# A change to a kernel

A Trainium2 kernel in raw Bass. Each change is traced through the code before it is run; then its result is given, and at the end why.

## The inputs

From the reference program:

~~~python
D_MODEL = 1024
BATCH = 1
SEQ = 1024
DEPTH = 1
CHUNK = 64
PLE_DIM = 256
EPS = 1e-6
A_HEADS = 4
A_DK = 128
A_DV = 128
A_WIDTH = A_HEADS * A_DV
B_HEADS = 8
B_HD = 64
B_WIDTH = B_HEADS * B_HD
B_LEFT_CHUNKS = 8
B_BAND = (B_LEFT_CHUNKS + 1) * CHUNK
MAX_REL = 128
N_REL = 2 * MAX_REL + 1
D_FF = ((8 * D_MODEL // 3 + 255) // 256) * 256
IN_SIZES = (A_HEADS * A_DK, A_HEADS * A_DK, A_WIDTH, A_WIDTH,
            B_WIDTH, B_WIDTH, B_WIDTH,
            D_MODEL, D_MODEL)
D_IN = sum(IN_SIZES)
DEPTH_2 = 2
N_A = max(1, DEPTH_2 // 2)
N_B = DEPTH_2 - N_A
D_RNN = 1280
RNN_BLOCKS = 10
RNN_BW = D_RNN // RNN_BLOCKS
CONV_WIDTH = 4
LRU_C = 8.0
N_HEADS = 8
QK_NOPE = 128
QK_ROPE = 64
V_DIM = 128
KV_RANK = 256
Q_RANK = 384
ROPE_THETA = 10000.0
Q_BLOCK = 128
ATTN_SCALE = (QK_NOPE + QK_ROPE) ** -0.5
_drawn_inputs = setup_inputs
def setup_inputs(seed=0):
    out = dict(first_inputs(seed))
    for name, value in second_inputs(seed + 1).items():
        if name != "x":
            out[name + "_2"] = value
    return out
def setup_inputs(seed=0):
    import zlib
    import numpy as np
    out = dict(_drawn_inputs(seed))
    spreads = {}
    factors = {'norm_mix_g': 6.799,
     'hgrn_onorm_g': 8.0,
     'attn_qnorm_g': 8.0,
     'attn_knorm_g': 8.0,
     'attn_rel_bias': 6.69,
     'norm_ffn_g': 6.873,
     'norm_ple_g': 8.0,
     'norm_a_2': 6.205,
     'b_rg_2': 8.0,
     'b_ig_2': 8.0,
     'norm_kv_2': 8.0,
     'kv_norm_2': 8.0,
     'norm_b_2': 8.0,
     'q_norm_2': 8.0,
     'final_norm_2': 2.838}
    for name, (base, spread) in spreads.items():
        noise = np.random.default_rng([zlib.crc32(name.encode()), seed]).standard_normal(out[name].shape)
        drawn = base * np.exp(spread * noise) if base else spread * noise
        out[name] = __import__('jax').numpy.asarray(drawn.astype(out[name].dtype))
    for name, factor in factors.items():
        out[name] = (out[name] * factor).astype(out[name].dtype)
    return out
~~~

## The kernel

This version passes the check below. Parts that the changes do not touch are left out, as marked.

~~~python
import numpy as np
from contextlib import ExitStack
import concourse.bass as bass
from concourse import mybir
F32 = mybir.dt.float32
F32R = mybir.dt.float32r
ACT = mybir.ActivationFunctionType
ALU = mybir.AluOpType
AX = mybir.AxisListType
P = 128
D = 1024
S = 1024
HALF = 512
EPS = 1e-6
DC = D // P
A_HEADS = 4
HEADS_B = 8
HD_B = 64
D_FF = 2816
FF_GROUPS = (8, 8, 6)
RNN = 1280
RB = RNN // P
HEADS_C = 8
SCALE_C = float((128 + 64) ** -0.5)
NEG = -1e30
LEVELS = (64, 32, 16, 8, 4, 2, 1)
NT = S // P
G_MIX, G_FFN, G_PLE, G_A, G_KV, G_B, G_FIN = 0, 8, 16, 24, 32, 40, 48
V_ONORM, V_QN, V_KN = 56, 57, 58
V_CB, V_LAM, V_BR, V_BI, V_CW = 59, 69, 79, 89, 99
V_KVN, V_CQN, V_EPS, V_CFAR, V_ONE = 139, 141, 144, 145, 153
# ... lines 32 to 41 left out
STAGE = {}
# ... lines 43 to 53 left out
K_UNIT = STAGE["uqr0"][0]
UNITS = LOADS - 2
MM_PER_UNIT = 16
GH = 2
CG = GH * P
# ... lines 59 to 130 left out
def fused_kernel(nc, a):
    ctx = ExitStack()
    with ctx:
# ... lines 134 to 145 left out
        MISC = RING + 24576
# ... lines 147 to 153 left out
        derived = at("derived_vectors", [P, 80], MISC + 21504 + 640)
        stat = at("softmax_stats", [P, 16], MISC + 21504 + 960)
        def V(c, n=1):
            return vec[:, c:c + n]
        eps = V(V_EPS)
        qk_gains = derived[:, 41:49]
        latent_gains = derived[:, 74:77]
# ... lines 161 to 164 left out
        ps = ctx.enter_context(nc.psum_tensor("ps", [P, 8, HALF], F32))
# ... lines 166 to 187 left out
        hqk = at("hgrn_decayed_qk", [P, NT * CG], R(0, 24))
# ... lines 189 to 259 left out
        s_free = [sem(f"bank{b}_read") for b in range(4)]
# ... lines 261 to 268 left out
        s_ldone, s_vchain = sem("derived_constants"), sem("vector_chain")
# ... lines 270 to 292 left out
        s_ri, s_sg, s_ix, s_a, s_T, s_rs, s_rw = [sem(f"rnn_{n}") for n in ("products", "sigmoid", "ix", "a", "tanh", "sqrt", "chain")]
        s_yg, s_yh, s_yl = sem("rnn_y"), sem("rnn_y_high"), sem("rnn_y_low")
        s_xs5, s_xld5, s_cconst = sem("x_spilled_2"), sem("x_reloaded_2"), sem("mla_constants")
        s_c2, s_cs, s_crstd, s_cw, s_cwh, s_cwl = [sem(f"latent_{n}") for n in ("square", "sum", "rstd", "chain", "high", "low")]
        s_rot, s_kr, s_cg = sem("k_rotated"), sem("k_rope_chain"), sem("mla_gate_silu")
        s_rotq, s_rqe, s_qready = [sem(f"q_rope_{n}") for n in ("rotated", "chain", "ready")]
        s_pread, s_normed = sem("mla_projection_read"), sem("mla_probs_normed")
        s_krH, s_krL, s_qrH, s_qrL = [sem(f"{n}_rope_{part}") for n in "kq" for part in ("high", "low")]
# ... lines 301 to 333 left out
        def half_part(k):
            return slice(k * 4 * CG, (k + 1) * 4 * CG)
# ... lines 336 to 341 left out
        def weight_source(n, p):
            if p in (5, 6):
                return weight_sums_of(n)[:, 0 if p == 5 else 1]
            unit, half = {1: (0, 0), 2: (0, 1), 3: (0, 1), 7: (1, 0), 4: (1, 1)}[p]
# ... lines 346 to 451 left out
        def _(pool):
# ... lines 453 to 466 left out
            def level_difference(g, n):
# ... lines 468 to 472 left out
                size, part = LEVELS[n // 2], half_part(n % 2)
                b_ = hb[:, part].rearrange("p (n w) -> p n w", w=2 * size)
                nc.gpsimd.tensor_tensor(hd[:, part].rearrange("p (n w) -> p n w", w=2 * size), b_,
                                        b_[:, :, size - 1:size].broadcast_to([P, 4 * CG // (2 * size), 2 * size]), ALU.subtract).then_inc(s_lD, 1)
# ... lines 477 to 524 left out
            def changed_in_place(n):
                A11, A12, A21 = [weight_source(n, p) for p in (1, 2, 7)]
                pool.wait_ge(*weight_low.at(product_index(n, 2) + 1))
                weight_summed(A12, A12, weight_sums_of(n)[:, 1], ALU.add, 4 * n + 2)
# ... lines 529 to 557 left out
            nc.gpsimd.tensor_tensor(derived[0:1, 72:73], V(V_ONE)[0:1], V(V_ONE)[0:1], ALU.add).then_inc(s_wh, 2 * FF)
            pool.wait_ge(s_wh, FF_UNIT + 2 * FF)
            nc.gpsimd.tensor_tensor(derived[0:1, 72:73], V(V_ONE)[0:1], V(V_ONE)[0:1], ALU.add).then_inc(s_split, 2 * FF)
# ... lines 561 to 596 left out
        band = Attention("band", [(c, j, min(j + 1, 5)) for j in reversed(range(NT)) for c in range(4)], HD_B, 1.0, probs_b, probsT_b)
        s_sums, s_invT, s_inverse = sem("band_block_inverted"), sem("band_inverse_transposed"), sem("band_inverse_copied")
        mla = Attention("mla", [(h, j, j + 1) for h in range(8) for j in reversed(range(NT))], P, SCALE_C, probs_c, probsT_c)
# ... lines 600 to 607 left out
        def _(pe):
            def tile(stage, i, j, slot, width, column, chunks, rhs, first_wait=None, between=None, low_chunk=None):
# ... lines 610 to 612 left out
                def chunk(h, n, c, r, low_r=None):
                    low_r = r if low_r is None else low_r
                    bank, tok = bank_of(stage, j, h), half_of(h)
# ... lines 616 to 618 left out
                    nc.tensor.matmul(ps[:, bank], wH, rhs[0][:, r, tok], start=(n == 0), stop=False)
                    nc.tensor.matmul(ps[:, bank], wH, rhs[1][:, low_r, tok], start=False, stop=False)
                    last = nc.tensor.matmul(ps[:, bank], wL, rhs[0][:, r, tok], start=False, stop=last_chunk)
# ... lines 622 to 659 left out
            def projected(stage, t, h, first=0, last=DC):
                bank, tok, slot = projection_bank(stage, t, h), half_of(h), (STAGE[stage][0] + t) % 2
                if first == 0:
                    if h == 0:
                        pe.wait_ge(s_split, STAGE[stage][0] + t + 1)
                    if bank < 4:
                        await_at_least(pe, s_free[bank], use_of(stage, 0, t))
# ... lines 667 to 670 left out
                for c in range(first, last):
                    wH, wL = w_high[:, slot, c * P:(c + 1) * P], w_low[:, slot, c * P:(c + 1) * P]
                    nc.tensor.matmul(ps[:, bank], wH, h1H[:, c, tok], start=(c == 0), stop=False)
                    nc.tensor.matmul(ps[:, bank], wH, h1L[:, c, tok], start=False, stop=False)
                    done = nc.tensor.matmul(ps[:, bank], wL, h1H[:, c, tok], start=False, stop=(c == DC - 1))
# ... lines 676 to 694 left out
            for g in range(2):
                za = f"za{g}"
                zf, zi, zq = [z[g][w] for w in "fiq"]
                pe.wait_ge(s_hk, 2 * (g + 1))
                for t in (4, 5):
                    unit_read(za, t)
                await_at_least(pe, s_hrstd, 4 * g)
                await_at_least(pe, s_hst, (NT - 1) * g)
                await_at_least(pe, s_hOe, NT * g)
# ... lines 704 to 710 stand in the diff
                    unit_read(za, t)
                for b in range(4):
                    pe.wait_ge(s_lP, PLACED * g + b + 1)
                    for k in range(4):
                        k0 = (4 * b + k) * P
                        last = nc.tensor.transpose(ps[:, 4 + b, k * P:(k + 1) * P], zi[:, k0:k0 + P], ident[:])
                    last.then_inc(s_iT, 1)
                filler(g, 1)
                for m in range(LEVEL_STEPS):
                    pe.wait_ge(s_lQ, LEVEL_STEPS * g + m + 1)
                    bank, size = level_bank(m), LEVELS[m // 2]
                    if m < 4:
                        pe.wait_ge(s_iTe, 4 * g + m + 1)
                    else:
# ... lines 725 to 733 stand in the diff
                pe.wait_ge(s_lP, PLACED * (g + 1))
                for b in range(4):
                    pe.wait_ge(s_kd, 2 * g + b // 2 + 1)
                    for k in range(4):
                        k0 = (4 * b + k) * P
                        last = nc.tensor.transpose(ps[:, 4 + b, k * P:(k + 1) * P], k_end[:, k0:k0 + P], ident[:])
# ... lines 740 to 747 left out
                for c in range(NT):
                    if c < NT - 1:
                        await_at_least(pe, s_hst, (NT - 1) * g + c)
                        for h in range(GH):
                            k0 = (c * GH + h) * P
                            last = nc.tensor.matmul(ps[:, 4, h * P:(h + 1) * P], k_end[:, k0:k0 + P], zi[:, k0:k0 + P], start=True, stop=True)
# ... lines 754 to 758 left out
                    for h in range(GH):
                        k0 = (c * GH + h) * P
                        out = ps[:, 5, h * P:(h + 1) * P]
                        last = nc.tensor.matmul(out, zi[:, k0:k0 + P], attn[:, k0:k0 + P], start=True, stop=(c == 0))
                        if c:
                            last = nc.tensor.matmul(out, states[g][:, (c - 1) % 2, h * P:(h + 1) * P], hd[:, k0:k0 + P], start=False, stop=True)
# ... lines 765 to 770 left out
            def band_sums(c):
                if c == 0:
                    pe.wait_ge(s_ldone, 3)
# ... lines 774 to 794 left out
            for t in range(2):
                band_sums(6 + t)
                unit_of("gates1", t)
            for t in range(2):
                unit_read("gates1", t)
            pe.wait_ge(s_vt, NT)
            pe.wait_ge(s_ldone, 3)
            pe.wait_ge(s_bn, DC)
            def band_scores(p):
# ... lines 804 to 811 left out
                for bank, column, first, tiles in segments:
                    for e in range(2):
                        rows = slice(64 * e, 64 * e + 64)
                        last = nc.tensor.matmul(ps[:, 2 * e + bank, column:column + tiles * P], qk_b[rows, c, j * P:(j + 1) * P],
# ... lines 816 to 823 left out
            def band_filler(p, part=None):
                first, last = {None: (0, 4), 0: (0, 2), 1: (2, 4)}[part]
                projected("gates2", p // 4, p // 2 % 2, 4 * (p % 2) + first, 4 * (p % 2) + last)
            def band_values(p):
# ... lines 828 to 830 left out
                for k, t in enumerate(band_key_order(j, nk)):
                    for e in range(2):
                        last = nc.tensor.matmul(ps[64 * e:64 * e + 64, BAND_OUT, c * P:(c + 1) * P], v_tok[:, t, (2 * c + e) * HD_B:(2 * c + e + 1) * HD_B],
                                                probsT_b[:, e, k * P:(k + 1) * P], start=(k == 0), stop=(k == nk - 1))
                last.then_inc(band.summed, 1)
            def band_inverses(p):
                pe.wait_ge(s_sums, p // 4 + 1)
                pe.wait_ge(band.copied, 2 * p + 1)
                for k in range(4):
                    last = nc.tensor.transpose(transposed_flat[:, k * P:(k + 1) * P], inverse_wide[:, k], ident[:])
# ... lines 841 to 852 stand in the diff
                elif p % 4 == 3:
                    band_filler(p, 0)
                    band_inverses(p)
                    band_filler(p, 1)
                    pe.wait_ge(s_inverse, p // 4 + 1)
                else:
                    band_filler(p)
# ... lines 860 to 864 left out
            def merge(i, j):
                pe.wait_ge(s_split, 2 * i + (j + u0 + 1))
                for part, rhs in enumerate(((oaH, oaL), (obH, obL))):
                    if isinstance(i, int) and i == 0 and j == 0:
                        pe.wait_ge(s_ol, 4 * (part + 1))
                    tile("merge", 2 * i + j, part, (u0 + j) % 2, P, 0, [(4 * part + c, c) for c in range(4)], rhs)
            items_of(pe, DC, merge)
            gemm("wout", (mgH, mgL), lambda r: (s_mgl, r + 1))
            def product(n, p):
                k = product_index(n, p)
                bank = product_bank(n, p)
# ... lines 876 to 883 left out
                for c in range(4):
# ... lines 885 to 888 left out
                    columns = slice(c * P, (c + 1) * P)
                    nc.tensor.matmul(ps[:, bank], wH[:, columns], H[:, c], start=c == 0, stop=False)
                    before_last = nc.tensor.matmul(ps[:, bank], wH[:, columns], L[:, c], start=False, stop=False)
                    last = nc.tensor.matmul(ps[:, bank], wL[:, columns], H[:, c], start=False, stop=c == 3)
# ... lines 893 to 921 left out
            def rnn_gates(n):
# ... lines 923 to 925 left out
                for g in range(2):
                    wH, wL = [w[:, g * P:(g + 1) * P] for w in (w_riH, w_riL)]
                    for h in range(2):
                        bank, tok = 4 + 2 * g + h, half_of(h)
                        nc.tensor.matmul(ps[:, bank], wH, convH[:, tok], start=True, stop=False)
                        nc.tensor.matmul(ps[:, bank], wH, convL[:, tok], start=False, stop=False)
                        nc.tensor.matmul(ps[:, bank], wL, convH[:, tok], start=False, stop=True).then_inc(s_ri, 1)
# ... lines 933 to 945 left out
            with pe.Fori(2, RB) as n:
                xg_block(n)
            gemm("wo1", (yH, yL), lambda r: (s_yl, r + 1), lambda: rnn_gates(RB - 1))
# ... lines 949 to 962 left out
            pe.wait_ge(s_ldone, 4)
            for h in range(2):
                nc.tensor.matmul(ps[:, 6 + h], rotate[:], tmp[:, half_of(h)], start=True, stop=True).then_inc(s_rot, 1)
            def mla_matmuls(m, i_tile, pitch, chunks, column, high_low, h):
                bank, slot = mla_bank(m), i_tile % 2
                H, L = high_low
                for c in range(chunks):
                    wH = w_high[:, slot, c * pitch + column:c * pitch + column + P]
                    wL = w_low[:, slot, c * pitch + column:c * pitch + column + P]
                    nc.tensor.matmul(ps[:, bank], wH, H[:, c, half_of(h)], start=(c == 0), stop=False)
                    nc.tensor.matmul(ps[:, bank], wH, L[:, c, half_of(h)], start=False, stop=False)
                    last = nc.tensor.matmul(ps[:, bank], wL, H[:, c, half_of(h)], start=False, stop=(c == chunks - 1))
                return last
            def mla_projection(m):
                p, i = m // 16, m % 16
                u0, bank = K_UNIT + 3 * p, mla_bank(m)
# ... lines 979 to 992 left out
                elif i in (3, 5):
                    h = i // 2 - 1
                    pe.wait_ge(s_pread, 16 * p + h + 1)
                    nc.tensor.matmul(ps[:, bank], rotate[:], q_rope[:, half_of(h)], start=True, stop=True).then_inc(s_rotq, 1)
# ... lines 997 to 1000 left out
                else:
                    slot = (u0 + 2) % 2
                    for k in range(2):
                        tok = slice((2 * (i - 8) + k) * P, (2 * (i - 8) + k + 1) * P)
                        out = ps[:, bank, k * 2 * P:(k + 1) * 2 * P]
# ... lines 1006 to 1012 left out
            def mla_scores(n):
# ... lines 1014 to 1020 left out
                queries = slice(j * P, (j + 1) * P)
                for b in range((nk + 3) // 4):
                    k0, k1 = b * HALF, min((b + 1) * HALF, nk * P)
                    bank = 2 * (n % 2) + b
                    out = ps[:, bank, 0:k1 - k0]
                    diagonal = k1 == nk * P
                    nc.tensor.matmul(out, q_nopeH[:, e, queries], k_nopeH[:, e, k0:k1], start=True, stop=False)
                    nc.tensor.matmul(out, q_nopeL[:, e, queries], k_nopeH[:, e, k0:k1], start=False, stop=False)
                    nc.tensor.matmul(out, q_nopeH[:, e, queries], k_nopeL[:, e, k0:k1], start=False, stop=False)
                    nc.tensor.matmul(out, q_ropeS[:, e, queries], k_ropeH[:, 0, k0:k1], start=False, stop=False)
# ... lines 1031 to 1074 left out
        def _(act):
# ... lines 1076 to 1106 left out
            for m in range(DC):
                act.wait_ge((s_x if m % 2 else s_xe)[m // 2], 16)
                nc.scalar.activation(h1H[:, m], x1[:, m], ACT.Copy, scale=V(G_MIX + m)).then_inc(s_h, 1)
# ... lines 1110 to 1113 left out
            nc.scalar.activation(derived[:, 21:31], V(V_LAM, RB), ACT.Abs).then_inc(s_ldone, 1)
            act.wait_ge(s_ldone, 1)
            nc.scalar.activation(derived[:, 31:41], derived[:, 21:31], ACT.Exp, scale=-1.0).then_inc(s_ldone, 1)
            act.wait_ge(s_bconst, 16)
            nc.scalar.activation(head_ones_r[:], head_ones[:], ACT.Copy)
            nc.scalar.activation(ident_r[:], ident[:], ACT.Copy).then_inc(s_ldone, 1)
            def unit_read(stage, t, h):
                act.wait_ge(s_free[bank_of(stage, t, h)], use_of(stage, 0, t) + 1)
            def forget_logarithm(g, k):
                zf, zq, part = z[g]["f"], z[g]["q"], half_part(k)
                for t in range(2):
                    unit_read(f"za{g}", t, k)
                for step, (f, src, scale, bias_) in enumerate(((ACT.Abs, zf, 1.0, 0.0), (ACT.Exp, zq, -1.0, 0.0), (ACT.Ln, zq, 1.0, 1.0))):
                    if step:
                        act.wait_ge(s_ha, 6 * g + 3 * k + step)
                    nc.scalar.activation(zq[:, part], src[:, part], f, scale=scale, bias=bias_).then_inc(s_ha, 1)
            def keys(g):
                for k in range(2):
                    act.wait_ge(s_hp, 4 * g + 2 * k + 2)
                    nc.scalar.activation(z[g]["f"][:, half_part(k)], z[g]["q"][:, half_part(k)], ACT.Exp).then_inc(s_hk, 1)
            def gate_silu(g):
                zg = z[g]["g"]
                for k in range(2):
                    for t in (2, 3):
                        unit_read(f"za{g}", t, k)
                    nc.scalar.activation(zg[:, half_part(k)], zg[:, half_part(k)], ACT.Silu).then_inc(s_hg, 1)
# ... lines 1140 to 1150 left out
            def k_end_decays(g, k):
                act.wait_ge(s_kb, 2 * g + k + 1)
                nc.scalar.activation(k_end[:, half_part(k)], k_end[:, half_part(k)], ACT.Exp, scale=-1.0).then_inc(s_ke, 1)
            def state_decays(g):
                for k in range(2):
                    act.wait_ge(s_lQ, LEVEL_STEPS * g + 13 + k)
                    nc.scalar.activation(hd[:, half_part(k)], hb[:, half_part(k)], ACT.Exp).then_inc(s_eb, 1)
# ... lines 1158 to 1162 left out
            for g in range(2):
                zi = z[g]["i"]
                decays(g, 0)
                decays(g, 1)
                for b in range(4):
                    act.wait_ge(s_iT, 4 * g + b + 1)
                    nc.scalar.activation(zi[:, b * 2 * CG:(b + 1) * 2 * CG], ps[:, 4 + b], ACT.Copy).then_inc(s_iTe, 1)
# ... lines 1170 to 1185 left out
                for c in range(NT):
                    part = slice(c * CG, (c + 1) * CG)
                    act.wait_ge(s_hO, NT * g + c + 1)
                    nc.scalar.activation(o_h[:, part], ps[:, 5, 0:CG], ACT.Copy, scale=float(P ** -0.5)).then_inc(s_hOe, 1)
                    act.wait_ge(s_hOe, NT * g + c + 1)
                    await_at_least(act, s_hn, NT * g + c - 1)
                    nc.scalar.activation(o_sq[g][:, c % 2], o_h[:, part], ACT.Square).then_inc(s_h2, 1)
# ... lines 1193 to 1201 left out
            def head_rstd(c):
                act.wait_ge(s_bsum, 2 * c + 2)
                await_at_least(act, s_bn, c)
                for h in range(2):
                    nc.scalar.activation(acc[:, half_of(h)], ps[:, 4 + h], ACT.Ln, bias=eps, scale=1.0 / HD_B).then_inc(s_bln, 1)
# ... lines 1207 to 1218 left out
            for h in range(2):
                act.wait_ge(s_gst[h], 16 * GATE_FIRST["gates1"])
# ... lines 1221 to 1423 left out
            def x_reloaded():
                act.wait_ge(s_mm, mm_count("xg", 2 * RB - 1, 1))
# ... lines 1426 to 1441 left out
            with act.Fori(1, RB - 1) as n:
                rnn_block(n)
            rnn_block(RB - 1)
            rnn_decay(RB - 1)
            y_high(RB - 1)
# ... lines 1447 to 1471 left out
            nc.scalar.activation(causal_r[:], causal[:], ACT.Copy).then_inc(s_ldone, 1)
# ... lines 1473 to 1490 left out
            def mla_rope_high(H):
                rows = slice(64 * (H % 2), 64 * (H % 2) + 64)
# ... lines 1493 to 1534 left out
            for h in range(2):
                act.wait_ge(s_free[bank_of("wob", 1, h)], use_of("wob", 3, 1) + 1)
                nc.scalar.activation(sq[:, 1, half_of(h)], x5[:, DC - 1, half_of(h)], ACT.Square).then_inc(s_fsq, 1)
                nc.scalar.activation(derived[0:1, 73:74], eps[0:1], ACT.Ln)
# ... lines 1539 to 1541 left out
        def _(dve):
            def low_of(L, source, H):
                return nc.vector.tensor_tensor(L, source, f32(H), ALU.subtract)
            def split_x(q, x, H, L, gain, before=None, squares=True, late=0, n=DC):
                def chunk(i, j):
# ... lines 1547 to 1550 left out
                    if squares:
                        if isinstance(i, int) and m == 0:
                            last = nc.vector.tensor_copy(acc[:], sq[:, j])
                        else:
                            dve.wait_ge(s_l, m + (8 * q + late))
                            last = nc.vector.tensor_tensor(acc[:], acc[:], sq[:, j], ALU.add)
# ... lines 1557 to 1563 left out
            def read(stage, i, j, h, operation):
                dve.wait_ge(s_mm, mm_count(stage, 2 * i + j, h))
                bank = bank_of(stage, j, h)
                operation(ps[:, bank]).then_inc(s_free[bank], 1)
# ... lines 1568 to 1573 left out
            def add_to(stage, x):
                def one(i, j):
                    for h in range(2):
                        xm = chunk_of(x, 2 * i + j)[..., half_of(h)]
                        read(stage, i, j, h, lambda p: nc.vector.tensor_tensor(xm, p, xm, ALU.add))
# ... lines 1579 to 1581 left out
            for m in range(DC):
# ... lines 1583 to 1585 left out
                else:
                    dve.wait_ge(s_sum0, m)
                    nc.vector.tensor_tensor(acc[:], acc[:], sq[:, m % 2], ALU.add).then_inc(s_sum0, 1)
# ... lines 1589 to 1592 left out
            def recurrent_read(g, t, h):
                dst = z[g][ZA_ORDER[t // 2]][:].rearrange("p (c h t) -> p c h t", h=GH, t=P)[:, 4 * h:4 * h + 4, t % 2]
                projection_read(f"za{g}", t, h, lambda p: nc.vector.tensor_tensor(
                    dst, p.rearrange("p (c t) -> p c t", c=4), rstd[:, half_of(h)].rearrange("p (c t) -> p c t", c=4), ALU.mult))
            def gates_read(stage, t, h):
                await_at_least(dve, s_gst[h], 16 * (GATE_FIRST[stage] + t))
                projection_read(stage, t, h, lambda p: nc.vector.tensor_tensor(gate_stage(stage)[:, h], p, rstd[:, half_of(h)], ALU.mult))
            def chunk_read(stage, destination, t, h):
                projection_read(stage, t, h, lambda p: nc.vector.tensor_tensor(destination[:, t, half_of(h)], p, rstd[:, half_of(h)], ALU.mult))
            def filler_read(g, slot):
                for half in halves_finished(slot):
                    stage, t, h = filler_of(g, half)
                    if stage == "za1":
                        if t == 4:
                            dve.wait_ge(s_hk, 4)
                        recurrent_read(1, t, h)
                    elif stage == "zv":
                        chunk_read("zv", v_raw, t, h)
                    else:
                        gates_read(stage, t, h)
            def log_forget(g, k):
                zf, zi, zq, part = z[g]["f"], z[g]["i"], z[g]["q"], half_part(k)
# ... lines 1615 to 1620 stand in the diff
                zi = z[g]["i"]
                if first == 0:
                    dve.wait_ge(s_hp, 4 * g + 4)
                for n in range(first, last):
                    done = nc.vector.tensor_tensor_scan(out=hb[:, n * P:(n + 1) * P], data0=ones[:], data1=zi[:, n * P:(n + 1) * P],
                                                        initial=0.0, op0=ALU.mult, op1=ALU.add)
                if last == NT * GH:
                    done.then_inc(s_hscan, 1)
            for t in range(4):
                for h in range(2):
# ... lines 1631 to 1640 stand in the diff
            def place_diagonal(g, b):
                dve.wait_ge(s_lS, PLACED * g + b + 1)
                nc.vector.copy_predicated(attn[:, b * 2 * CG:(b + 1) * 2 * CG].rearrange("p (g t) -> p g t", t=P),
                                          masks[:, 7:8, :].bitcast(mybir.dt.int32).broadcast_to([P, 4, P]),
                                          ps[:, 4 + b].rearrange("p (g t) -> p g t", t=P)).then_inc(s_lP, 1)
            def place(g, m):
                size = LEVELS[m // 2]
                late = lambda t: t.rearrange("p g (n two s) -> p g n two s", two=2, s=size)[:, :, :, 1]
                dve.wait_ge(s_lS, PLACED * g + DIAG + m + 1)
                nc.vector.copy_predicated(late(attn[:, half_part(m % 2)].rearrange("p (g t) -> p g t", t=P)),
                                          late(masks[:, m // 2:m // 2 + 1, :].bitcast(mybir.dt.int32)).broadcast_to([P, 8, 64 // size, size]),
                                          ps[:, level_bank(m)].rearrange("p (g n s) -> p g n s", g=8, s=size)).then_inc(s_lP, 1)
            def decayed(g, n):
                two = lambda t: t[:, half_part(n % 2)].rearrange("p (n two s) -> p n two s", two=2, s=LEVELS[n // 2])
                dve.wait_ge(s_lE, LEVEL_STEPS * g + n + 1)
                nc.vector.tensor_tensor(two(hqk)[:, :, 1], two(hd)[:, :, 1], two(z[g]["q"])[:, :, 1], ALU.mult)
                nc.vector.tensor_tensor(two(hqk)[:, :, 0], two(hd)[:, :, 0], two(z[g]["f"])[:, :, 0], ALU.mult).then_inc(s_lQ, 1)
            def k_to_end(g, k):
                dve.wait_ge(s_ke, 2 * g + k + 1)
                nc.vector.tensor_tensor(k_end[:, half_part(k)], k_end[:, half_part(k)], z[g]["f"][:, half_part(k)], ALU.mult).then_inc(s_kd, 1)
            def q_decayed(g, k):
                dve.wait_ge(s_eb, 3 * g + k + 1)
                nc.vector.tensor_tensor(hd[:, half_part(k)], hd[:, half_part(k)], z[g]["q"][:, half_part(k)], ALU.mult).then_inc(s_qe, 1)
            def state_updated(g, c):
# ... lines 1665 to 1672 left out
                for h in range(GH):
                    hs = slice(h * P, (h + 1) * P)
                    last = nc.vector.scalar_tensor_tensor(out=new[:, hs], in0=old[:, hs], scalar=chunk_decay[:, c * GH + h:c * GH + h + 1],
                                                          in1=ps[:, 4, hs], op0=ALU.mult, op1=ALU.add)
                last.then_inc(s_hst, 1)
            def o_gated(g, q):
                part = slice(q * 2 * CG, (q + 1) * 2 * CG)
                dve.wait_ge(s_hrstd, 4 * g + q + 1)
                nc.vector.scalar_tensor_tensor(out=o_h[:, part], in0=o_h[:, part], scalar=V(V_ONORM), in1=o_rstd[g][:, q % 2],
# ... lines 1682 to 1684 left out
                by_head = lambda t: t[:, part].rearrange("p (c h t) -> p h c t", c=2, h=GH)
                nc.vector.tensor_tensor(oa[g][:, :, 2 * q * P:(2 * q + 2) * P].rearrange("p h (c t) -> p h c t", c=2),
                                        by_head(o_h), by_head(z[g]["g"]), ALU.mult).then_inc(s_hout, 1)
            for g in range(2):
# ... lines 1689 to 1698 left out
                filler_read(g, 0)
                for l in range(7):
                    for half in range(2):
                        m = 2 * l + half
                        place(g, m)
                        if l < 6:
# ... lines 1705 to 1712 stand in the diff
                    filler_read(g, LEVEL_SLOT + l - 1)
                filler_read(g, KEY_SLOT - 1)
                if g == 0:
                    dve.wait_ge(s_eb, 3)
                    dve.wait_ge(s_kb, 2)
                for c in range(NT):
# ... lines 1719 to 1721 left out
                        o_gated(g, c // 2 - 1)
                    if g == 0 and c < 4:
                        log_decay(1, 4 * c, 4 * c + 4)
                    if g == 0 and c == 4:
                        dve.wait_ge(s_hscan, 2)
                    filler_read(g, STATE_SLOT + c - 1)
# ... lines 1728 to 1757 stand in the diff
                                               in1=acc[:], op0=ALU.mult, op1=ALU.mult).then_inc(s_bn, 1)
            def bias_prepared():
                dve.wait_ge(s_bconst, 32)
                for h in range(HEADS_B):
                    nc.vector.tensor_scalar(bias[:, h], bias[:, h], V(V_CFAR + h), None, ALU.subtract).then_inc(s_bias, 1)
# ... lines 1763 to 1769 left out
            for t in range(8):
                for h in range(2):
                    chunk_read("zqk", qk_b, t, h)
                if t >= 2:
                    head_normed(t - 2)
                squares_low_of(t)
# ... lines 1776 to 1784 stand in the diff
            def band_max(p, e):
                c, _, nk = band.items[p]
                q, near, scores = (2 * p + e) % 4, min(nk, 2) * P, band_scores_of(p, e)
                if e == 0:
                    dve.wait_ge(band.scored, p + 1)
                if nk == 5:
                    nc.vector.memset(scores[64:128, 4 * P:4 * P + 64], NEG)
                nc.vector.tensor_tensor(scores[:, 0:near], scores[:, 0:near], bias[:, 2 * c + e, 256 - near:256], ALU.add).then_inc(s_biased, 1)
# ... lines 1793 to 1799 left out
            def band_block_inverted(p):
                c, j, _ = band.items[p]
                if c == 3:
                    dve.wait_ge(band.probed, 2 * p + 2)
                    nc.vector.reciprocal(band_stat[:, 1, j % 2], band_stat[:, 0, j % 2]).then_inc(band.inverted, 1)
                    dve.wait_ge(band.inverted, p // 4 + 1)
                    await_at_least(dve, s_invT, p // 4)
                    nc.vector.tensor_copy(inverse_wide[:].rearrange("p c (e d) -> p (c e) d", e=2),
                                          band_stat[:, 1, j % 2].unsqueeze(2).broadcast_to([P, HEADS_B, HD_B])).then_inc(s_sums, 1)
# ... lines 1809 to 1816 left out
            for p in range(N):
# ... lines 1818 to 1825 left out
                if p % 2:
                    gates_read("gates2", p // 4, p // 2 % 2)
# ... lines 1828 to 1831 left out
            gates_read("gates2", 8, 0)
            gates_read("gates2", 8, 1)
# ... lines 1834 to 1836 left out
            for h in range(2):
                gates_read("gates2", 9, h)
# ... lines 1839 to 1842 left out
            def merge(i, j):
                m = 2 * i + j
                dve.wait_ge(s_gs, m + 1)
                for part in range(2):
                    for h in range(2):
                        dve.wait_ge(s_mm, mm_count("merge", m * 2 + part, h))
                        g = gate_in[:, j, part, half_of(h)]
                        nc.vector.tensor_tensor(g, ps[:, 2 * part + h], g, ALU.mult).then_inc(s_free[2 * part + h], 1)
                dve.wait_ge(s_free[3], m + (STAGE["merge"][1] // 2 + 1))
                nc.vector.tensor_tensor(gate_in[:, j, 0], gate_in[:, j, 0], gate_in[:, j, 1], ALU.add).then_inc(s_mg, 1)
# ... lines 1853 to 1856 left out
            def gain(c):
                return V(G_FFN + c)
# ... lines 1859 to 1871 left out
            def late_change_block(c):
                dve.wait_ge(*block_raw.at(12))
                nc.vector.scalar_tensor_tensor(out=raw(4, c), in0=x2[:, 4 + c, half_of(0)], scalar=gain(4 + c), in1=raw(6, c),
                                               op0=ALU.mult, op1=ALU.add).then_inc(block_raw.semaphore, 1)
                dve.wait_ge(*corner_term.at(c + 6))
                scaled_difference(raw(7, c), x2[:, c, half_of(1)], gain(c), corner_terms_sb[:, c % 2]).then_inc(block_raw.semaphore, 1)
            for m in range(DC):
# ... lines 1879 to 1885 left out
                elif m < DC - 1:
                    dve.wait_ge(s_l, DC + m)
                    nc.vector.tensor_tensor(acc[:], acc[:], sq[:, m % 2], ALU.add)
# ... lines 1889 to 1902 left out
            nc.vector.tensor_tensor(acc[:], acc[:], sq[:, 1], ALU.add).then_inc(s_l, 1)
# ... lines 1904 to 1908 left out
            def result(n, p, out, other):
                dve.wait_ge(*product_done.at(product_index(n, p) + 1))
                nc.vector.tensor_tensor(out, ps[:, product_bank(n, p)], other, ALU.add).then_inc(result_read.semaphore, 1)
                dve.wait_ge(*result_read.at(5 * n + {2: 1, 3: 2, 6: 3, 7: 4, 4: 5}[p]))
            def summed(out, first, second):
                nc.vector.tensor_tensor(out, first, second, ALU.add).then_inc(result_sum.semaphore, 1)
# ... lines 1915 to 2024 left out
            def ple_add(i, j):
# ... lines 2026 to 2031 left out
                nc.vector.tensor_tensor(chunk_of(x2, m), chunk_of(x2, m), tmp[:], ALU.add).then_inc(s_pz, 1)
# ... lines 2033 to 2039 left out
            def recurrence(n, between=None):
                dve.wait_ge(s_rs, n + 1)
                nc.vector.scalar_tensor_tensor(out=r_buf[:], in0=chunk_of(xb, n), scalar=1.0, in1=r_buf[:],
                                               op0=ALU.add, op1=ALU.mult).then_inc(s_rw, 1)
# ... lines 2044 to 2048 left out
                nc.vector.tensor_tensor_scan(out=r_buf[:], data0=xb[:].rearrange("p c t -> p (c t)")[:, bass.ds(n * S, S)], data1=i_buf[:], initial=0.0,
                                             op0=ALU.mult, op1=ALU.add).then_inc(s_rw, 1)
# ... lines 2051 to 2059 left out
            def rnn_block(n):
# ... lines 2061 to 2069 left out
                nc.vector.tensor_scalar(conv[:], x, w(3), vec[:, bass.ds(n + V_CB, 1)], ALU.mult, ALU.add).then_inc(s_cv, 1)
                for k in (1, 2, 3):
                    dve.wait_ge(s_cv, 4 * n + k)
                    nc.vector.scalar_tensor_tensor(out=conv[:, k:], in0=x[..., 0:S - k], scalar=w(3 - k), in1=conv[:, k:],
                                                   op0=ALU.mult, op1=ALU.add).then_inc(s_cv, 1)
# ... lines 2075 to 2095 left out
            dve.wait_ge(s_ix, RB)
# ... lines 2097 to 2127 left out
            for k, (stage, chunks, src, H, L, gains) in enumerate((("dkv", 2, ckv, ckvH, ckvL, V(V_KVN, 2)), ("cq", 3, cq, cqH, cqL, latent_gains))):
# ... lines 2129 to 2134 left out
                for c in range(1, chunks):
# ... lines 2136 to 2138 left out
                    nc.vector.tensor_tensor(acc[:], acc[:], latent_squares[:], ALU.add).then_inc(latent_added.semaphore, 1)
# ... lines 2140 to 2153 left out
            nc.vector.tensor_tensor(k_rope[:], k_rope[:], sq[:, 0], ALU.add).then_inc(s_kr, 1)
            dve.wait_ge(s_krH, 1)
            low_of(k_ropeL[:, 0], k_rope[:], k_ropeH[:, 0]).then_inc(s_krL, 1)
            def mla_read(m):
                p, i = m // 16, m % 16
                t, bank = i // 12, ps[:, mla_bank(m)]
                if i in (0, 1):
                    dve.wait_ge(s_mm, mla_done(m))
                    nc.vector.tensor_copy(q_rope[:, half_of(i)], bank).then_inc(s_pread, 1)
                elif i in (3, 5):
# ... lines 2164 to 2166 left out
                    nc.vector.tensor_tensor(turned, bank, cos_sin[:, 1, half_of(h)], ALU.mult).then_inc(s_pread, 1)
# ... lines 2168 to 2170 left out
                    nc.vector.tensor_tensor(x, x, turned, ALU.add).then_inc(s_qready, 1)
                elif i in (2, 4, 12, 13, 6, 7, 14, 15):
# ... lines 2173 to 2175 left out
                    low_of(L[:, t, half_of(h)], bank, H[:, t, half_of(h)]).then_inc(s_pread, 1)
                else:
# ... lines 2178 to 2180 left out
                    nc.vector.tensor_copy(v_mla[p % 2][:, r:r + 2].rearrange("p r n -> p (r n)"), bank).then_inc(s_pread, 1)
# ... lines 2182 to 2190 left out
            def mla_inverse(n):
                q = n % 4
                dve.wait_ge(mla.probed, n + 1)
                nc.vector.reciprocal(stat[:, 12 + q:13 + q], stat[:, 8 + q:9 + q]).then_inc(mla.inverted, 1)
# ... lines 2195 to 2235 left out
            for h in range(2):
# ... lines 2237 to 2239 left out
                nc.vector.tensor_tensor(acc[:, half_of(h)], acc[:, half_of(h)], sq[:, 1, half_of(h)], ALU.add).then_inc(s_fsum, 1)
# ... lines 2241 to 2341 left out
~~~

## The check

Each version is built for the chip and then run in the instruction-level simulator with its race detector on. The run must end, and the outputs must be finite and agree with the reference within bounds. A version can fail by a data race, a semaphore race, a deadlock, NaN or inf, wrong values, a read of memory that it has not written, or a refusal by the build. The simulator fills memory that was never written with NaN and refuses most reads of bytes that still belong to an earlier tile.

## Change 1, to the kernel above

~~~diff
--- before.py
+++ after.py
@@ -704,7 +704,13 @@
                 for b in range(4):
                     for k in range(4):
                         k0 = (4 * b + k) * P
-                        last = nc.tensor.matmul(ps[:, 4 + b, k * P:(k + 1) * P], zf[:, k0:k0 + P], zq[:, k0:k0 + P], start=True, stop=True)
+                        if g == 0:
+                            last = nc.tensor.matmul(ps[:, 4 + b, k * P:(k + 1) * P], zf[:, k0:k0 + P], zq[:, k0:k0 + P], start=True, stop=True)
+                            continue
+                        for half in range(2):
+                            tokens = slice(k0 + 64 * half, k0 + 64 * half + 64)
+                            last = nc.tensor.matmul(ps[64 * half:64 * half + 64, 4 + b, k * P + 64 * half:k * P + 64 * half + 64],
+                                                    zf[:, tokens], zq[:, tokens], start=True, stop=True)
                     last.then_inc(s_lS, 1)
                 filler(g, 0)
                 for t in (6, 7):
@@ -725,9 +731,14 @@
                         pe.wait_ge(s_lP, PLACED * g + DIAG + m - 3)
                     for k in range(8):
                         k0 = (8 * (m % 2) + k) * P
-                        queries = hqk[:, k0:k0 + P].rearrange("p (n two s) -> p n two s", two=2, s=size)[:, :, 1]
-                        out = ps[:, bank, k * 64:(k + 1) * 64].rearrange("p (n s) -> p n s", s=size)
-                        last = nc.tensor.matmul(out, hqk[:, k0:k0 + P], queries, start=True, stop=True)
+                        if size == 64:
+                            last = nc.tensor.matmul(ps[0:64, bank, k * 64:(k + 1) * 64], hqk[:, k0:k0 + 64], hqk[:, k0 + 64:k0 + P], start=True, stop=True)
+                            continue
+                        for half in range(2):
+                            keys = hqk[:, k0 + 64 * half:k0 + 64 * half + 64]
+                            queries = keys.rearrange("p (n two s) -> p n two s", two=2, s=size)[:, :, 1]
+                            out = ps[64 * half:64 * half + 64, bank, k * 64 + 32 * half:k * 64 + 32 * half + 32].rearrange("p (n s) -> p n s", s=size)
+                            last = nc.tensor.matmul(out, keys, queries, start=True, stop=True)
                     last.then_inc(s_lS, 1)
                     if m % 2:
                         filler(g, LEVEL_SLOT + m // 2)
@@ -841,12 +852,12 @@
                 last.then_inc(s_invT, 1)
             band_scores(0)
             for p in range(len(band.items)):
+                if p == 0:
+                    band_filler(p)
                 if p + 1 < len(band.items):
                     band_scores(p + 1)
                 if p:
                     band_values(p - 1)
-                else:
-                    band_filler(p)
                 band_transposes(p, 0)
                 if p == 0:
                     pass
@@ -1615,6 +1626,8 @@
                 dve.wait_ge(s_ha, 6 * g + 3 * k + 3)
                 nc.vector.scalar_tensor_tensor(out=zi[:, part], in0=zf[:, part], scalar=0.0, in1=zq[:, part],
                                                op0=ALU.min, op1=ALU.subtract).then_inc(s_hp, 1)
+            def log_key(g, k):
+                zf, zi, zq, part = z[g]["f"], z[g]["i"], z[g]["q"], half_part(k)
                 dve.wait_ge(s_hp, 4 * g + 2 * k + 1)
                 nc.vector.tensor_tensor(zq[:, part], zi[:, part], zf[:, part], ALU.subtract).then_inc(s_hp, 1)
             def log_decay(g, first, last):
@@ -1631,10 +1644,40 @@
                     recurrent_read(0, t, h)
             for k in range(2):
                 log_forget(0, k)
+                log_key(0, k)
             log_decay(0, 0, NT * GH)
             dve.wait_ge(s_hk, 2)
             dve.wait_ge(s_hscan, 1)
-            for t in range(4, 8):
+            chain = [0]
+            def link(instruction):
+                chain[0] += 1
+                instruction.then_inc(s_vchain, 1)
+                dve.wait_ge(s_vchain, chain[0])
+            def derive_vectors():
+                dve.wait_ge(s_ldone, 2)
+                e, s_, s2, poly = derived[:, 31:41], derived[:, 41:51], derived[:, 51:61], derived[:, 61:71]
+                link(nc.vector.tensor_scalar(s2, e, 2.0, None, ALU.add))
+                link(nc.vector.reciprocal(s_, s2))
+                link(nc.vector.tensor_tensor(s_, e, s_, ALU.mult))
+                link(nc.vector.tensor_tensor(s2, s_, s_, ALU.mult))
+                link(nc.vector.tensor_scalar(poly, s2, 1.0 / 15, 1.0 / 13, ALU.mult, ALU.add))
+                for k in (11, 9, 7, 5, 3, 1):
+                    link(nc.vector.tensor_tensor(poly, poly, s2, ALU.mult))
+                    link(nc.vector.tensor_scalar(poly, poly, 1.0 / k, None, ALU.add))
+                link(nc.vector.tensor_tensor(poly, poly, s_, ALU.mult))
+                link(nc.vector.tensor_scalar(s2, V(V_LAM, RB), -1.0, 0.0, ALU.mult, ALU.max))
+                link(nc.vector.scalar_tensor_tensor(out=s2, in0=poly, scalar=2.0, in1=s2, op0=ALU.mult, op1=ALU.add))
+                link(nc.vector.tensor_scalar(derived[:, 1:11], s2, -8.0, None, ALU.mult))
+                link(nc.vector.tensor_scalar(derived[:, 11:21], s2, 4.0, None, ALU.mult))
+                link(nc.vector.tensor_scalar(latent_gains, V(V_CQN, 3), SCALE_C, None, ALU.mult))
+                for c in range(DC):
+                    link(nc.vector.tensor_scalar(qk_gains[:, c:c + 1], V(V_QN if c < 4 else V_KN), float(HD_B ** -0.5) if c < 4 else 1.0,
+                                                 None, ALU.mult))
+            for t in range(4, 6):
+                for h in range(2):
+                    recurrent_read(0, t, h)
+            derive_vectors()
+            for t in range(6, 8):
                 for h in range(2):
                     recurrent_read(0, t, h)
             dve.wait_ge(s_hm, 16)
@@ -1705,8 +1748,8 @@
                             decayed(g, m + 2)
                     if l in (1, 3):
                         k_to_end(g, l // 2)
-                    if g == 0 and l in (3, 4):
-                        log_forget(1, l - 3)
+                    if g == 0 and 2 <= l <= 5:
+                        (log_forget if l % 2 == 0 else log_key)(1, l // 2 - 1)
                     if l == 6:
                         q_decayed(g, 0)
                         q_decayed(g, 1)
@@ -1728,30 +1771,6 @@
                 filler_read(g, LAST_SLOT - 1)
             o_gated(1, 3)
             filler_read(1, LAST_SLOT)
-            chain = [0]
-            def link(instruction):
-                chain[0] += 1
-                instruction.then_inc(s_vchain, 1)
-                dve.wait_ge(s_vchain, chain[0])
-            dve.wait_ge(s_ldone, 2)
-            e, s_, s2, poly = derived[:, 31:41], derived[:, 41:51], derived[:, 51:61], derived[:, 61:71]
-            link(nc.vector.tensor_scalar(s2, e, 2.0, None, ALU.add))
-            link(nc.vector.reciprocal(s_, s2))
-            link(nc.vector.tensor_tensor(s_, e, s_, ALU.mult))
-            link(nc.vector.tensor_tensor(s2, s_, s_, ALU.mult))
-            link(nc.vector.tensor_scalar(poly, s2, 1.0 / 15, 1.0 / 13, ALU.mult, ALU.add))
-            for k in (11, 9, 7, 5, 3, 1):
-                link(nc.vector.tensor_tensor(poly, poly, s2, ALU.mult))
-                link(nc.vector.tensor_scalar(poly, poly, 1.0 / k, None, ALU.add))
-            link(nc.vector.tensor_tensor(poly, poly, s_, ALU.mult))
-            link(nc.vector.tensor_scalar(s2, V(V_LAM, RB), -1.0, 0.0, ALU.mult, ALU.max))
-            link(nc.vector.scalar_tensor_tensor(out=s2, in0=poly, scalar=2.0, in1=s2, op0=ALU.mult, op1=ALU.add))
-            link(nc.vector.tensor_scalar(derived[:, 1:11], s2, -8.0, None, ALU.mult))
-            link(nc.vector.tensor_scalar(derived[:, 11:21], s2, 4.0, None, ALU.mult))
-            link(nc.vector.tensor_scalar(latent_gains, V(V_CQN, 3), SCALE_C, None, ALU.mult))
-            for c in range(DC):
-                link(nc.vector.tensor_scalar(qk_gains[:, c:c + 1], V(V_QN if c < 4 else V_KN), float(HD_B ** -0.5) if c < 4 else 1.0,
-                                             None, ALU.mult))
             def head_normed(c):
                 dve.wait_ge(s_brstd, 2 * c + 2)
                 nc.vector.scalar_tensor_tensor(out=qk_b[:, c], in0=qk_b[:, c], scalar=qk_gains[:, c:c + 1],
@@ -1776,9 +1795,9 @@
                 if t == 3:
                     bias_prepared()
             for t in range(2):
-                for h in range(2):
-                    gates_read("gates1", t, h)
+                gates_read("gates1", t, 0)
                 head_normed(6 + t)
+                gates_read("gates1", t, 1)
             for h in range(2):
                 dve.wait_ge(s_gst[h], 16 * GATE_FIRST["gates1"])
             N = len(band.items)
~~~

### Trace

1. The diff, hunk by hunk.
 - PE diagonal: for `g == 1`, each 128x128 product into banks 4 to 7 becomes two 64x64 products on partition halves.
 - PE levels: for `size == 64`, one product on `ps[0:64]`; otherwise two half products of 32 columns each, from `hqk` into `level_bank(m)`.
 - PE band loop: `band_filler(0)` moves ahead of `band_scores(1)`.
 - DVE: `log_forget` is split into `log_forget` and `log_key`; semaphore `s_hp`, buffers `z[g]` f, i, q.
 - DVE: `chain`, `link` and the derived-vector block move between the za0 reads for t=5 and t=6; `derived`, `s_vchain`, `s_ldone`.
 - DVE: group 1 calls spread from l=3,4 to l=2..5.
 - DVE: the `gates1` h=1 read moves behind `head_normed(6 + t)`.

2. Diagonal shapes. For half=1, k=0, b=0: `tokens` is 64:128, the output is `ps[64:128, 4, 64:128]`, the stationary `zf[:, 64:128]` gives M=64, and the moving operand has 64 columns. K is 128 partitions. The output starts at partition 64, a start the Trainium skill allows for column tiles (0/32/64/96). `band_values` likewise writes `ps[64 * e:64 * e + 64, ...]` from full-height stationaries. No bank is crossed: k=3 ends at column 512.

3. What does `place_diagonal` read where nothing is now written? It reads all of `ps[:, 4 + b]` under `masks[:, 7:8]`. Written are the blocks [0:64, 0:64] and [64:128, 64:128] of each group. The unwritten blocks hold keys and queries from different halves. `zf`·`zq` carries no decay between positions, so it is right only for key equal to query; with seven level masks at indices 0 to 6, index 7 must be the diagonal. The diagonal lies inside the written blocks. The predicate copies rather than multiplies, so stale values do not reach `attn`.

4. Are the stale bytes ever-written bytes? For g=0 the branch keeps the full product, so banks 4 to 7 are covered over 128 partitions and 512 columns, and the `zi` transposes then cover them again. For g=1 those bytes still hold finite g=0 data. `start=True` clears written bits over the bank and the touched quadrants, but by the PSUM page the data stays readable. Nothing accumulates here: every product is start and stop. No NaN source appears.

5. Level arithmetic. m=0, size 64: stationary `hqk[:, k0:k0+64]`, moving `hqk[:, k0+64:k0+128]`, output 64 columns at k*64, rows 0:64. `late` selects queries 64..127, and only keys 0..63 belong to that level. m=4, size 16, half=1: `keys` has 64 columns, n=2, so queries have 32 columns; output rows 64:128, columns k*64+32 to k*64+64, viewed as n=2, s=16. `place` reads each group as n=64/16=4, so n=2,3 are the late blocks of the second half: a match. m=13, size 1: 32 blocks of 1 column per half, again 64 per group. Size 32: n=1, also consistent.

6. Do the level masks exclude cross-half pairs? The former full product also formed a value for a key in one 2s block and a query in another, with `hqk` decayed relative to different reference points. Those values were not valid, and a mask admitting them would have overwritten level 0's entries. So masks for size 32 and below stay inside a 2s block, hence inside one half. Unwritten quadrants are never selected.

7. Ordering on those banks. Step m waits for `s_iTe` when m < 4, else for the placement of m-4, as before; `last.then_inc(s_lS, 1)` still fires once per step, on the last half. Matmuls complete in program order by the TensorE page, so the single increment covers all sixteen. For size 64 the loop `continue`s with `last` set.

8. `band_filler(0)`: `projected("gates2", 0, 0, 0, 4)` waits on `s_split`. Could this need `band_scores(1)`? The split belongs to Pool and weights; lines 667 to 670 hold any other bank wait and are left out. The filler already preceded every transpose, so only a wait fed by scores of p=1 could turn round; no printed line shows one.

9. Derived vectors. The wait `s_ldone >= 2` could stall: ACT issues the Abs and Exp before `forget_logarithm(0, ...)`, and DVE has already passed `dve.wait_ge(s_hk, 2)`, which ACT signals later in its own program. So it is met. Scratch columns are 41:71; `qk_gains` reuses 41:49 only after the last read of `s_`; 72 and 73 belong to the dummy writes of Pool and ACT. Each link waits on its own count, so same-engine read-after-write is covered. `chain`, `link` and `derive_vectors` are defined before use, and the `s_vchain` count stays the same. V_LAM is read after ACT, which read it first, signalled. The later readers on DVE come after in DVE order.

10. `s_hp` values. g=0: forget gives 1, key waits 1 and gives 2, then 3, waits 3, 4. g=1: l=2 calls `log_forget(1, 0)` (5), l=3 `log_key(1, 0)` waits 5 (6), l=4 `log_forget(1, 1)` (7), l=5 `log_key(1, 1)` waits 7 (8). `l // 2 - 1` gives 0,0,1,1. The scan's `s_hp >= 8` follows in the state loop.

11. Can the earlier `log_forget(1, 0)` hang? It waits `s_ha >= 9`, needing ACT `forget_logarithm(1, 0)`, which needs za1 t=0 and t=1 of half 0, that is the first three halves if halves run t then h. DVE has by then read slots 0, 1 and 2 (`filler_read(g, 0)`, then `LEVEL_SLOT + l - 1` for l=0,1, if LEVEL_SLOT is 2). One half per slot would exactly suffice; the packing is left out. ACT's placement among the level decays (1170 to 1185) is left out too: by l=2 DVE has issued `decayed` up to n=7, so ACT may reach n=9 without a cycle.

12. The later `log_key(1, 1)`: `keys(1)` then signals `s_hk` 4, awaited by `filler_read` at za1 t=4, the ninth half. At l=4 only slots up to 5 are read, fewer than nine halves at one per slot. At l=5 the key call stands before `filler_read`. A `keys(1)` placed before decays 12 on ACT would hang, but that placement is not printed.

13. `gates1` order. `head_normed(6)` needs `s_brstd >= 14`, from `band_sums(6)`, which PE issues before `unit_of("gates1", 0)`. `head_normed(7)` needs `band_sums(7)`, issued after that unit, whose banks were freed by earlier zqk reads. `head_rstd(7)` waits `s_bn >= 7`, given by `head_normed(6)`. The delayed h=1 read frees its bank afterwards and nothing printed in this chain needs it sooner. `acc` and `rstd` are separate operands.

14. Weighing. No printed line yields a wrong value, a race or an illegal operand. The riskiest new access is the full-bank read of `place` over quadrants not written this step; it is closed by the predicate and by the full g=0 diagonal product and transposes. The remaining risk is a hang from the earlier `log_forget(1, 0)` against unseen filler packing and ACT order. The forecast is a pass, with deadlock as the runner-up.

Verdict before the run: it passes the check (chance of passing: 77 in 100).

### Result

The version passed the check. It also gave the right result on a Trainium2 chip.

## Why change 1 passed

A near version read memory that it had not written, or went out of bounds:

~~~text
RuntimeError: Attempt to read data for psum tensor ps (id: 1) accessed memory that's partially uninitialized
~~~

From that version to this one:

~~~diff
--- before.py
+++ after.py
@@ -705,4 +705,7 @@
                     for k in range(4):
                         k0 = (4 * b + k) * P
+                        if g == 0:
+                            last = nc.tensor.matmul(ps[:, 4 + b, k * P:(k + 1) * P], zf[:, k0:k0 + P], zq[:, k0:k0 + P], start=True, stop=True)
+                            continue
                         for half in range(2):
                             tokens = slice(k0 + 64 * half, k0 + 64 * half + 64)
~~~

The weakest place is the read of whole PSUM banks after products that now write only blocks of them. `place_diagonal` passes all of `ps[:, 4 + b]` to `copy_predicated`. With half products only, each 128x128 group has two 64x64 blocks written, half its elements.

The line that keeps it right is `if g == 0:` with the full product: in group 0 it writes all 128 partitions and 4 x 128 = 512 columns of banks 4 to 7 before `s_lS` lets DVE read. In group 1 the off-diagonal blocks hold earlier finite data, and the predicate, taken from `masks[:, 7:8]`, keeps them out of `attn`.

The near version differs only by lacking that branch. Its message, that `ps` is "partially uninitialized", names no bank or instruction; likely it is a `place_diagonal` in group 0, since the `zi` transposes that fill these banks wait on `s_lP` and come later. The deciding rule follows from that message taken with the masked read: the simulator counts the whole operand as read, masked elements included.

For `place`, the transposes into `ps[:, 4 + b]` have already covered the banks, if `level_bank` stays in 4 to 7; its body is not printed. The second half's output starts at partition 64, which the TensorE page allows.

The trace in hindsight. Step 4 decided it: "For g=0 the branch keeps the full product".

Step 14 is off: the "full-bank read of `place`" is not the read that needs the branch, because the transposes precede it. That read is `place_diagonal` in group 0. Step 14 rightly names the product and the transposes beside the predicate: by the near run a mask alone does not excuse a read of unwritten bytes; it protects only values. Step 7's "all sixteen" holds for the split levels; at size 64 there are eight products.

Steps 8, 11 and 12 rested on left-out bank waits, filler packing and ACT order; the pass settles those hang doubts for this build. Step 3's reading of mask 7 as the diagonal was an inference that the right result supports.

To carry over. When a PSUM product is cut down to the blocks that a mask keeps, check that something has written the rest of the operand before its first predicated read, separately for the first loop pass, since masked elements still count as read.
